# A change to a kernel

A Trainium2 kernel in raw Bass for eight cores. Each change is traced through the code before it is run; then its result is given, and at the end why.

## The inputs

From the reference program:

~~~python
D_MODEL = 1024
BATCH = 8
SEQ = 2048
DEPTH = 2
DEC_BATCH = 128
DEC_SEQ = 1
PAST_LEN = 16384
PAGE_SIZE = 128
N_MIXERS = 2
N_POOL_LAYERS = (DEPTH + N_MIXERS - 1) // N_MIXERS
N_CONV_LAYERS = DEPTH // N_MIXERS
POOL_WINDOWS = (2, 4, 8, 16)
N_POOL_GROUPS = len(POOL_WINDOWS)
POOL_GROUP = D_MODEL // N_POOL_GROUPS
POOL_STATE = max(POOL_WINDOWS) - 1
CONV_WIDTH = 3
CONV_STATE = CONV_WIDTH - 1
D_CONV = D_MODEL
D_FF = 4 * D_MODEL
N_MEM = 256
MEM_HEADS = 4
MEM_HEAD_DIM = D_MODEL // MEM_HEADS
EPS = 1e-6
kernel_name = "hybrid_pool_shortconv_memxattn_step"
def setup_inputs(seed: int = 0) -> dict:
    key = jax.random.key(seed)
    ks = jax.random.split(key, 24)
    f32 = jnp.float32
    nrm = lambda k, shape, s: jax.random.normal(k, shape, f32) * s
    gain = lambda k, shape: 1.0 + 0.05 * jax.random.normal(k, shape, f32)
    mem_shape = (DEPTH, DEC_BATCH, N_MEM, MEM_HEADS, MEM_HEAD_DIM)
    return {
        "x_prompt": nrm(ks[0], (BATCH, SEQ, D_MODEL), 1.0),
        "x_sample": nrm(ks[1], (DEC_BATCH, DEC_SEQ, D_MODEL), 1.0),
        "state_pool": nrm(ks[2], (N_POOL_LAYERS, DEC_BATCH, POOL_STATE, D_MODEL), 1.0),
        "state_conv": nrm(ks[3], (N_CONV_LAYERS, DEC_BATCH, CONV_STATE, D_CONV), 1.0),
        "cache_mem_k": nrm(ks[4], mem_shape, 1.0),
        "cache_mem_v": nrm(ks[5], mem_shape, 1.0),
        "mem_prompt": nrm(ks[6], (BATCH, N_MEM, D_MODEL), 1.0),
        "g_mix": gain(ks[7], (DEPTH, D_MODEL)),
        "g_attn": gain(ks[8], (DEPTH, D_MODEL)),
        "g_mem": gain(ks[9], (DEPTH, D_MODEL)),
        "g_ffn": gain(ks[10], (DEPTH, D_MODEL)),
        "g_final": gain(ks[11], (D_MODEL,)),
        "w_pool": nrm(ks[12], (N_POOL_LAYERS, N_POOL_GROUPS, POOL_GROUP, POOL_GROUP), POOL_GROUP ** -0.5),
        "pool_scale": 0.5 + 0.1 * jax.random.normal(ks[13], (N_POOL_LAYERS, D_MODEL), f32),
        "w_conv_in": nrm(ks[14], (N_CONV_LAYERS, D_MODEL, 3 * D_CONV), D_MODEL ** -0.5),
        "w_conv": nrm(ks[15], (N_CONV_LAYERS, CONV_WIDTH, D_CONV), CONV_WIDTH ** -0.5),
        "w_conv_out": nrm(ks[16], (N_CONV_LAYERS, D_CONV, D_MODEL), D_CONV ** -0.5),
        "w_q": nrm(ks[17], (DEPTH, D_MODEL, D_MODEL), D_MODEL ** -0.5),
        "w_kv": nrm(ks[18], (DEPTH, D_MODEL, 2 * D_MODEL), D_MODEL ** -0.5),
        "w_o": nrm(ks[19], (DEPTH, D_MODEL, D_MODEL), D_MODEL ** -0.5),
        "w_up": nrm(ks[20], (DEPTH, D_MODEL, D_FF), D_MODEL ** -0.5),
        "w_down": nrm(ks[21], (DEPTH, D_FF, D_MODEL), D_FF ** -0.5),
    }
~~~

## The kernel

This version passes the check below. Parts that the changes do not touch are left out, as marked.

~~~python
import contextlib
from bisect import bisect_right
import numpy as np
import concourse.bass as bass
import concourse.mybir as mybir
from concourse.bass_utils import run_bass_kernel_spmd
F32 = mybir.dt.float32
BF16 = mybir.dt.bfloat16
AF = mybir.ActivationFunctionType
ALU = mybir.AluOpType
AX = mybir.AxisListType
PE, ACT, DVE, POOL, SP = "pe", "act", "dve", "pool", "sp"
NCORES = 8
D = 1024
NCH = 8
SEQ = 2048
NS = 16
NTOK = SEQ + NS
NMEM = 256
EPS = 1e-6
PSB = 1 << 24
MEM_BYTES = 212736
TILES = [(0, 416, 416, 0), (416, 416, 416, 0), (832, 416, 416, 0), (1248, 416, 416, 0), (1664, 400, 384, 16)]
NT = len(TILES)
TW = 416
R_MIX, R_ATTN, R_MEM, R_FFN, R_FINAL, R_PSCALE, R_WCONV = 0, 2, 4, 6, 8, 9, 10
NGV = 13
NBC = 4 * 160 + 4 * 48
TAIL = 128
POOL_WINDOWS = (2, 4, 8, 16)
N_ATT_S = (7, 8)
NQC = 4
class V:
    __slots__ = ("ap", "ivs", "excl")
    def __init__(self, ap, ivs, excl=False):
        self.ap, self.ivs, self.excl = ap, ivs, excl
class Op:
    __slots__ = ("eng", "kind", "fn", "chan", "idx", "sig", "val", "cwaits", "dwaits")
class Seg:
    __slots__ = ("w", "rc", "rd")
    def __init__(self):
        self.w, self.rc, self.rd = None, {}, []
    def copy(self):
        s = Seg()
        s.w, s.rc, s.rd = self.w, dict(self.rc), list(self.rd)
        return s
class Tracker:
    def __init__(self):
        self.bounds = [0, 1 << 40]
        self.segs = [Seg()]
    def _split(self, x):
        i = bisect_right(self.bounds, x) - 1
        if self.bounds[i] == x:
            return i
        self.bounds.insert(i + 1, x)
        self.segs.insert(i + 1, self.segs[i].copy())
        return i + 1
# ... lines 58 to 72 left out
class Prog:
    def __init__(self):
        self.q = {e: [] for e in (PE, ACT, DVE, POOL, SP)}
        self.tr = Tracker()
        self.chan_count = {}
        self.last = {}
    def add(self, eng, kind, fn, reads, writes, chan=None, after=()):
        op = Op()
        op.eng, op.kind, op.fn, op.chan = eng, kind, fn, chan
# ... lines 82 to 84 left out
        for v in reads:
            for lo, hi in v.ivs:
                self.tr.access(lo, hi, op, v.excl, deps)
        for v in writes:
            for lo, hi in v.ivs:
                self.tr.access(lo, hi, op, True, deps)
        deps.update(after)
        deps.discard(op)
        cw, dw = {}, {}
# ... lines 94 to 110 left out
def _prod(xs):
    r = 1
    for x in xs:
        r *= x
    return r
def build_program():
    nc = bass.Bass("TRN2", target_bir_lowering=False)
    P = Prog()
    def din(name, shape):
        return nc.dram_tensor(name, list(shape), F32, kind="ExternalInput").ap()
    def dout(name, shape):
        return nc.dram_tensor(name, list(shape), F32, kind="ExternalOutput").ap()
# ... lines 123 to 149 left out
    q_d = nc.dram_tensor("qrows", [2, NQC, NS, D], BF16, kind="Internal").ap()
    memn_d = nc.dram_tensor("memn1", [128, NCH * NMEM], BF16, kind="Internal").ap()
    es = contextlib.ExitStack()
    MEM = es.enter_context(nc.sbuf_tensor("MEM", [128, MEM_BYTES // 2], BF16))
    PS = es.enter_context(nc.psum_tensor("PS", [128, 8, 512], F32))
    def DV(ap):
        return V(ap, [])
    class T:
        def __init__(self, off, dt, shape):
            assert off % 4 == 0
            self.off, self.dt, self.shape = off, dt, tuple(shape)
            self.esz = 4 if dt == F32 else 2
            n = _prod(shape)
# ... lines 163 to 173 left out
            for d in reversed(shape):
                st.append(s)
                s *= d
            self.strides = tuple(reversed(st))
        def __call__(self, *idx, p=None):
            idx = list(idx) + [slice(None)] * (len(self.shape) - len(idx))
            rng = []
            for i, d in zip(idx, self.shape):
                if isinstance(i, int):
                    rng.append((i, i + 1))
                else:
# ... lines 185 to 187 left out
                    rng.append((a, b))
            key = (slice(None) if p is None else slice(p[0], p[1]),) + tuple(idx)
            ap = self.ap[key]
            k = len(self.shape)
            while k > 1 and rng[k - 1] == (0, self.shape[k - 1]):
                k -= 1
            ivs = []
            def rec(dim, base):
                if dim == k - 1:
                    a, b = rng[dim]
                    lo = base + a * self.strides[dim]
                    hi = base + b * self.strides[dim]
                    ivs.append((self.off + lo * self.esz, self.off + hi * self.esz))
                    return
                for i in range(rng[dim][0], rng[dim][1]):
                    rec(dim + 1, base + i * self.strides[dim])
            rec(0, 0)
            return V(ap, ivs)
    def sl(a, b):
        return slice(a, b)
    def PSv(bank, a, b, m=128):
        return V(PS[0:m, bank, a:b], [(PSB + bank * 2048, PSB + (bank + 1) * 2048)], excl=True)
    def PSr(bank, pat, m=128, **kw):
        return V(PS[0:m, bank, :].rearrange(pat, **kw), [(PSB + bank * 2048, PSB + (bank + 1) * 2048)], excl=True)
    def PSr2(bank):
        return V(PS[:, bank, 0:NCH * NS].rearrange("p (c b) -> p c b", c=NCH), PSv(bank, 0, 1).ivs, True)
    bank_ctr = [0]
    bank_mod = [7]
    def nxt():
        b = bank_ctr[0] % bank_mod[0]
        bank_ctr[0] += 1
        return b
    top = [0]
    def palloc(dt, shape):
        t = T(top[0], dt, shape)
        top[0] += (t.nbytes + 63) // 64 * 64
        return t
    X = palloc(F32, [NCH, NTOK])
# ... lines 226 to 228 left out
    SLOT = [palloc(BF16, [NCH, D]) for _ in range(3)]
    IDF = palloc(F32, [128])
    IDB = palloc(BF16, [128])
    ONESB = palloc(BF16, [128])
    G = palloc(F32, [NCH, 16])
    HALO = palloc(F32, [NCH, 2])
    SS = palloc(F32, [4, 8])
    PBZ = [palloc(BF16, [8, NS]) for _ in range(2)]
    QS = palloc(BF16, [D])
    OB = T(QS.off, BF16, [256])
    RDS = palloc(F32, [1])
    OTS = palloc(BF16, [NCH, NS])
    PALL = T(OTS.off, BF16, [8, NS])
    SCR0 = top[0]
    SLOT += [palloc(BF16, [NCH, D]) for _ in range(2)]
    SCRB = top[0]
    SCR_BYTES = MEM_BYTES - SCR0
    class Scratch:
        def __init__(self, at=SCR0):
            self.top = at
        def alloc(self, dt, shape):
            t = T(self.top, dt, shape)
            self.top += (t.nbytes + 63) // 64 * 64
            assert self.top <= MEM_BYTES, ("scratch overflow", self.top - SCR0, SCR_BYTES)
            return t
    def mm(out, lhsT, rhs, start, stop):
        P.add(PE, "c", lambda e, o=out.ap, l=lhsT.ap, r=rhs.ap: e.matmul(out=o, lhsT=l, rhs=r, start=start, stop=stop),
              [lhsT, rhs], [out])
    def mmx(out, lhsT, rhs, start, stop, is_transpose=False):
        P.add(PE, "c", lambda e, o=out.ap, l=lhsT.ap, r=rhs.ap: e.matmul(out=o, lhsT=l, rhs=r, start=start, stop=stop,
                                                                   is_transpose=is_transpose, skip_group_check=True),
              [lhsT, rhs], [out])
    def tp(out, in_, ident):
        P.add(PE, "c", lambda e, o=out.ap, i=in_.ap, d=ident.ap: e.transpose(out=o, in_=i, identity=d), [in_, ident], [out])
    def dot(out, in0, in1, acc):
        P.add(DVE, "c", lambda e, o=out.ap, a=in0.ap, b=in1.ap, c=acc.ap: e.scalar_tensor_tensor(
            out=o, in0=a, scalar=1.0, in1=b, op0=ALU.mult, op1=ALU.mult, accum_out=c), [in0, in1], [acc])
    def sumsq(out, in_, acc):
        P.add(ACT, "c", lambda e, o=out.ap, i=in_.ap, a=acc.ap: e.activation(out=o, in_=i, func=AF.Square, accum_out=a), [in_], [out, acc])
    def recip(out, in_):
        P.add(DVE, "c", lambda e, o=out.ap, i=in_.ap: e.reciprocal(out=o, in_=i), [in_], [out])
    def act(out, in_, func, scale=1.0, bias=0.0):
        rd = [in_]
        sc = scale
        if isinstance(scale, V):
            rd.append(scale)
            sc = scale.ap
        P.add(ACT, "c", lambda e, o=out.ap, i=in_.ap: e.activation(out=o, in_=i, func=func, bias=bias, scale=sc), rd, [out])
    def stt(out, in0, scalar, in1, op0, op1, eng=DVE):
        rd = [in0, in1]
        sc = scalar
        if isinstance(scalar, V):
            rd.append(scalar)
            sc = scalar.ap
        P.add(eng, "c", lambda e, o=out.ap, a=in0.ap, b=in1.ap: e.scalar_tensor_tensor(out=o, in0=a, scalar=sc, in1=b, op0=op0, op1=op1),
              rd, [out])
    def tt(out, in0, in1, op, eng=DVE):
        P.add(eng, "c", lambda e, o=out.ap, a=in0.ap, b=in1.ap: e.tensor_tensor(out=o, in0=a, in1=b, op=op), [in0, in1], [out])
    def tsc(out, in0, s1, op0, eng=DVE):
        rd = [in0]
        sc = s1
        if isinstance(s1, V):
            rd.append(s1)
            sc = s1.ap
        P.add(eng, "c", lambda e, o=out.ap, a=in0.ap: e.tensor_scalar(out=o, in0=a, scalar1=sc, scalar2=None, op0=op0), rd, [out])
    def cp(out, in_, eng=DVE):
        if eng == ACT:
            P.add(ACT, "c", lambda e, o=out.ap, i=in_.ap: e.copy(out=o, in_=i), [in_], [out])
        else:
            P.add(eng, "c", lambda e, o=out.ap, i=in_.ap: e.tensor_copy(out=o, in_=i), [in_], [out])
    def red(out, in_, eng=DVE):
        P.add(eng, "c", lambda e, o=out.ap, i=in_.ap: e.tensor_reduce(out=o, in_=i, axis=AX.X, op=ALU.add), [in_], [out])
    def memset(out, val, eng=DVE):
        P.add(eng, "c", lambda e, o=out.ap: e.memset(o, val), [], [out])
    def dma(q, out, in_, chan, after=()):
        return P.add(q, "d", lambda e, o=out.ap, i=in_.ap: e.dma_start(out=o, in_=i), [in_], [out], chan=chan, after=after)
    evac_ctr = [0]
    def evac_eng():
        evac_ctr[0] += 1
        return ACT if evac_ctr[0] % 2 else DVE
    def wsrc_sq(ap2d):
        return ap2d.rearrange("(kc p) e -> p kc e", p=128)
# ... lines 311 to 325 left out
    def claim(name, at=None):
        i = slot_free.pop(0) if at is None else at
        if at is not None:
            slot_free.remove(at)
        slot_of[name] = i
        return SLOT[i]
    def free(*names):
        for name in names:
            slot_free.append(slot_of.pop(name))
    USLOT = [T(U3OFF + i * NCH * D * 2, BF16, [NCH, D]) for i in range(2)]
    def load_u(name, i):
        dma(POOL, USLOT[i](), DV(wsrc_sq(wsrc[name])), f"wu{i}")
        return USLOT[i]
    def load(name, at=None):
        t = claim(name, at)
        dma(POOL, t(), DV(wsrc_sq(wsrc[name])), f"w{slot_of[name]}")
    pieces = []
    def load_slowly(name):
        pieces.extend((name, kc) for kc in range(NCH))
    def trickle():
        if pieces:
            name, kc = pieces.pop(0)
            if kc == 0:
                claim(name)
            dma(POOL, W(name)(kc), DV(wsrc_sq(wsrc[name])[:, kc, :]), f"w{slot_of[name]}")
    def W(name):
        return SLOT[slot_of[name]]
    dma(SP, IDF(), DV(ident_d), "ci")
    memset(ONESB(), 1.0)
    memset(HALO(), 0.0)
    BUF = [T(SCRB + i * NCH * TW * 2, BF16, [NCH, TW]) for i in range(4)]
    def norm_a(ti, U, n=None, parts=1):
        c0 = TILES[ti][0]
        n = n or TILES[ti][1]
        w = NCH // parts
        for a in range(0, NCH, w):
            act(U(sl(a, a + w), sl(0, n)), X(sl(a, a + w), sl(c0, c0 + n)), AF.Square)
    def norm_b(ti, grow, U, RSTD, n=None):
        norm_r(ti, U, RSTD, n)
        norm_s(ti, grow, U, RSTD, n)
    def norm_p(ti, U, RSTD, n=None):
        n = n or TILES[ti][1]
        bk = nxt()
        for i in range(2):
            for h in range(4):
                mmx(V(PS[32 * h:32 * h + 32, bk, 0:n], PSv(bk, 0, 1).ivs, True), ONESB(sl(0, 32)), U(4 * i + h, sl(0, n)), i == 0, i == 1)
        hi, lo = [T(RSTD.off + i * n * 2, BF16, [n]) for i in range(2)]
        cp(hi(), PSv(bk, 0, n), eng=ACT)
        tt(lo(), PSv(bk, 0, n), hi(), ALU.subtract)
    def norm_r(ti, U, RSTD, n=None):
        n = n or TILES[ti][1]
        bk = nxt()
        for i in range(2):
            mm(PSv(bk, 0, n), ONESB(), T(RSTD.off + i * n * 2, BF16, [n])(), i == 0, i == 1)
        act(PSv(bk, 0, n), PSv(bk, 0, n), AF.Ln, scale=1.0 / (32 * D), bias=EPS)
        act(RSTD(sl(0, n)), PSv(bk, 0, n), AF.Exp, scale=-0.5)
    def norm_s(ti, grow, U, RSTD, n=None, cs=range(NCH)):
        c0 = TILES[ti][0]
        n = n or TILES[ti][1]
        for c in cs:
            stt(U(c, sl(0, n)), X(c, sl(c0, c0 + n)), G(c, sl(grow, grow + 1)), RSTD(sl(0, n)), ALU.mult, ALU.mult)
# ... lines 387 to 389 left out
    def project(Wt, memn, dst, st, od, k, chan):
        bk = nxt()
        for j in range(2):
            c = 2 * k + j
            for kc in range(NCH):
                mm(PSv(bk, j * NMEM, (j + 1) * NMEM), Wt(kc, sl(c * 128, (c + 1) * 128)), memn(kc), kc == 0, kc == NCH - 1)
        cp(st(), PSv(bk, 0, 2 * NMEM), eng=ACT)
        cp(dst, V(st.ap.rearrange("p (j n) -> p j n", j=2), st().ivs), eng=DVE)
        dma(SP, DV(od[2 * k * 128:(2 * k + 2) * 128, :].rearrange("(j p) n -> p j n", p=128)),
            V(st.ap.rearrange("p (j n) -> p j n", j=2), st().ivs), chan)
    def prelude():
        bank_mod[0] = 8
        su = Scratch(U3OFF)
        MEMN = su.alloc(BF16, [NCH, NMEM])
        SQJ = su.alloc(BF16, [D])
        TR = su.alloc(BF16, [NCH, NMEM])
        ST = [su.alloc(F32, [512]) for _ in range(3)]
        PLB = [su.alloc(BF16, [NCH, 128]) for _ in range(2)]
        WQT = [su.alloc(BF16, [NCH, 128]) for _ in range(2)]
        UTM = [su.alloc(BF16, [D]) for _ in range(2)]
# ... lines 410 to 412 left out
        XSR, UCB = b1.alloc(F32, [D]), b1.alloc(BF16, [D])
        UF = T(BUF[2].off, F32, [D])
        SCB = T(BUF[3].off, F32, [4, 256])
        STB = [b3.alloc(BF16, [D]) for _ in range(2)]
        UTM += [b3.alloc(BF16, [D]), T(BUF[2].off + UF.nbytes, BF16, [D])]
        PLS = b3.alloc(BF16, [NCH, NS])
        assert b3.top <= BUF[3].off + BUF[3].nbytes and b1.top <= BUF[1].off + BUF[1].nbytes
        STAT = T(SCRB + 4 * NCH * TW * 2, F32, [3, 20])
        SK, SQ_, SV, SO, SQK = [claim(nm) for nm in ("wk0", "wq0", "wv0", "wo0", "wqk0")]
        sv = Scratch(SV.off)
        XB = [sv.alloc(F32, [D]) for _ in range(4)]
        XB = XB[0:2] + [T(BUF[i].off, F32, [D]) for i in range(3)] + XB[2:4]
        NXB = len(XB)
        so = Scratch(SO.off)
        BANDS = so.alloc(BF16, [NBC])
        WP = so.alloc(BF16, [2, 4, 256])
        WPS = so.alloc(BF16, [2, 4, 256])
        GBC = so.alloc(F32, [D])
        MEMN1 = T(GBC.off, BF16, [NCH, NMEM])
        sk = Scratch(SQK.off)
        MR = [sk.alloc(F32, [D]) for _ in range(2)]
        WPF = [sk.alloc(F32, [4, 256]) for _ in range(2)]
        def st_(row, i, p=None):
            return STAT(row, sl(i, i + 1), p=p)
        def xrow(tb):
            return XB[tb % NXB]()
        def xload(tb):
            dma(SP, xrow(tb), DV(x_d[tb * 128:(tb + 1) * 128, :]), f"x{tb % NXB}")
        def rstd(i, p=None):
            act(st_(1, i, p), st_(0, i, p), AF.Ln, scale=1.0 / D, bias=EPS)
            act(st_(2, i, p), st_(1, i, p), AF.Exp, scale=-0.5)
        memset(STAT(), 1.0)
        act(st_(0, 19), st_(0, 18), AF.Exp)
        xload(0)
        dma(SP, GV2(p=(0, NGV)), DV(gv_d), "c")
        xload(1)
        dma(POOL, BANDS(), DV(bands_d), "wp")
        for cc in range(2):
            dma(POOL, WPF[cc](), DV(wpool_d[cc].rearrange("p (g e) -> p g e", g=4)), "wpf")
        dma(POOL, SCB(), DV(gv_d[R_PSCALE:R_PSCALE + 1, :].broadcast_to([128, D])), "wpf")
        xload(2)
        xload(3)
        for nb in range(2):
            dma(SP, MR[nb](), DV(mem_d[nb * 128:(nb + 1) * 128, :]), "mr")
        for tb in range(4, NXB):
            xload(tb)
        cp(IDB(), IDF())
        def gains():
            bk = nxt()
            for c in range(NCH):
                tp(PSv(bk, c * 16, c * 16 + NGV), GV2(sl(c * 128, (c + 1) * 128), p=(0, NGV)), V(IDF.ap[0:NGV, 0:NGV], IDF().ivs))
            cp(G(sl(0, NCH), sl(0, NGV)), V(PS[:, bk, 0:128].rearrange("p (c r) -> p c r", c=NCH)[:, :, 0:NGV], PSv(bk, 0, 1).ivs, True))
        def poolw():
            for cc in range(2):
                for g in range(4):
                    stt(WP(cc, g), WPF[cc](g), G(2 * g + cc, sl(R_MIX, R_MIX + 1)), SCB(g), ALU.mult, ALU.mult)
        def weights():
            dma(POOL, SK(), DV(wsrc_sq(wsrc["wk0"])), f"w{slot_of['wk0']}", after=(P.last[ACT],))
        def poolws():
            for cc in range(2):
                tt(WPS(cc), WPF[cc](), SCB(), ALU.mult, eng=POOL)
            dma(POOL, SQ_(), DV(wsrc_sq(wsrc["wq0"])), f"w{slot_of['wq0']}")
            for i in range(2):
                dma(POOL, STB[i](p=(0, 120)), DV(spool_d[i * 120:(i + 1) * 120, :]), "stb")
        def stA(tb):
            u = UTM[tb % 4]
            sumsq(u(), xrow(tb), st_(0, tb))
            rstd(tb)
            tsc(u(), xrow(tb), st_(2, tb), ALU.mult)
        def last_rows():
            tb = 15
            pr = (96, 128)
            stt(UF(p=pr), XB[tb % NXB](p=pr), st_(2, tb, pr), GBC(p=pr), ALU.mult, ALU.mult)
            dma(SP, DV(npp_d), UF(p=(113, 128)), "uf")
        def stB(tb):
            bks = [nxt(), nxt()]
# ... lines 489 to 502 left out
        def stC(tb):
# ... lines 504 to 519 left out
            if tb == 11:
                dma(SP, GBC(), DV(gv_d[R_MIX:R_MIX + 1, :].broadcast_to([128, D])), "gbc")
                dma(SP, XSR(p=(0, NS)), DV(xs_d), "xsr")
            if tb == 15:
                last_rows()
                dma(POOL, SV(), DV(wsrc_sq(wsrc["wv0"])), f"w{slot_of['wv0']}")
        def mem_stats():
            for nb in range(2):
                sumsq(SQJ(), MR[nb](), st_(0, 16 + nb))
                rstd(16 + nb)
                tsc(MR[nb](), MR[nb](), st_(2, 16 + nb), ALU.mult)
        def mem_turn(half):
# ... lines 532 to 544 left out
            if half == 1:
                spill.append(dma(SP, DV(memn_d), V(MEMN1.ap.rearrange("p c n -> p (c n)"), MEMN1().ivs), "spill"))
        st_ctr = [0]
        def kv(name, od, k):
            i = st_ctr[0] % 3
            st_ctr[0] += 1
            project(W(name), MEMN, TR(sl(2 * k, 2 * k + 2)), ST[i], od[0], k, f"rst{i}")
        def wq_turn(dc):
            wt = WQT[dc % 2]
            for half in range(2):
                bk = nxt()
                for j in range(4):
                    c = half * 4 + j
                    mm(PSv(bk, j * 128, (j + 1) * 128), W("wq0")(dc, sl(c * 128, (c + 1) * 128)), IDB(), True, True)
                cp(wt(sl(half * 4, half * 4 + 4)), PSr(bk, "p (j t) -> p j t", j=4), eng=evac_eng())
        def foldk(dc):
            wt = WQT[dc % 2]
            for hp in range(2):
                bk = nxt()
                for hh in range(2):
                    for j in range(2):
                        c = 4 * hp + 2 * hh + j
                        mm(PSv(bk, hh * 256, (hh + 1) * 256), wt(c), TR(c), j == 0, j == 1)
                cp(SQK(dc, sl(hp * 512, (hp + 1) * 512)), PSv(bk, 0, 512), eng=evac_eng())
        def foldv(h, nb):
            for half in range(2):
                bk = nxt()
                for j in range(2):
                    c = 2 * h + j
                    mm(PSv(bk, 0, 512), TR(c, sl(nb * 128, (nb + 1) * 128)), W("wo0")(c, sl(half * 512, (half + 1) * 512)), j == 0, j == 1)
                cp(W("vwo0")(2 * h + nb, sl(half * 512, (half + 1) * 512)), PSv(bk, 0, 512), eng=evac_eng())
        P16 = (0, NS)
        def samples_a():
            bk = nxt()
            for c in range(NCH):
                tp(PSv(bk, c * 16, c * 16 + 16), XSR(sl(c * 128, (c + 1) * 128), p=P16), V(IDF.ap[0:NS, 0:NS], IDF().ivs))
            cp(X(sl(0, NCH), sl(SEQ, NTOK)), V(PS[:, bk, 0:128].rearrange("p (c r) -> p c r", c=NCH), PSv(bk, 0, 1).ivs, True))
            sumsq(UCB(p=P16), XSR(p=P16), st_(0, 18, P16))
            rstd(18, P16)
            stt(XSR(p=P16), XSR(p=P16), st_(2, 18, P16), GBC(p=P16), ALU.mult, ALU.mult)
            cp(UCB(p=P16), XSR(p=P16))
            dma(SP, DV(nps_d[:, 14, :]), XSR(p=P16), "ucf")
        def samples_b():
            bk = nxt()
            for c in range(NCH):
                wi = c // 2
                sb = 640 + wi * 48
                out = PSv(bk, c * 16, c * 16 + 16)
                mm(out, STB[0](sl(c * 128, (c + 1) * 128), p=(0, 120)), BANDS(sl(sb, sb + 16), p=(0, 120)), True, False)
                mm(out, STB[1](sl(c * 128, (c + 1) * 128), p=(0, 120)), BANDS(sl(sb + 16, sb + 32), p=(0, 120)), False, False)
                mm(out, UCB(sl(c * 128, (c + 1) * 128), p=P16), BANDS(sl(sb + 32, sb + 48), p=P16), False, True)
            cp(PLS(), V(PS[:, bk, 0:128].rearrange("p (c b) -> p c b", c=NCH), PSv(bk, 0, 1).ivs, True), eng=ACT)
        def samples_c():
            bk = nxt()
            for g in range(4):
                for j in range(2):
                    ec = 2 * g + j
                    for cc in range(2):
                        mm(PSv(bk, ec * 16, ec * 16 + 16), WPS(cc, g, sl(j * 128, (j + 1) * 128)), PLS(2 * g + cc), cc == 0, cc == 1)
            xv = X(sl(0, NCH), sl(SEQ, NTOK))
            tt(xv, V(PS[:, bk, 0:128].rearrange("p (c b) -> p c b", c=NCH), PSv(bk, 0, 1).ivs, True), xv, ALU.add)
            dma(POOL, SO(), DV(wsrc_sq(wsrc["wo0"])), f"w{slot_of['wo0']}")
        extra = {s: [] for s in range(20)}
# ... lines 608 to 613 left out
        for k in range(4):
            extra[13 + k].append(lambda k=k: kv("wk0", mk_d, k))
        extra[11].append(lambda: norm_a(0, BUF[0], parts=2))
        extra[12].append(lambda: norm_p(0, BUF[0], RSTDE))
# ... lines 618 to 633 left out
        for dc in range(NCH):
# ... lines 635 to 641 left out
            if dc == 5:
                samples_c()
        late.extend(lambda k=k: kv("wv0", mv_d, k) for k in range(4))
        late.extend(lambda h=h, nb=nb: foldv(h, nb) for h in range(4) for nb in range(2))
    RSTDE = T(U3OFF + U3_BYTES - TW * 4, F32, [TW])
    RSTDQ = T(QS.off, F32, [TW])
    SEQS = [[0, 4, 1, 2, 3]] * 2
    def first_norm(l, RSTD):
        norm_b(SEQS[l][0], R_ATTN + l, BUF[0], RSTD)
    def kv1_fill():
        TRK = T(BUF[1].off, BF16, [NCH, NMEM])
        TRV = [T(BUF[1].off + TRK.nbytes, BF16, [4, NMEM]), T(QS.off, BF16, [4, NMEM])]
# ... lines 654 to 656 left out
        def begin():
            load("wk1")
            s = Scratch(claim("kvx").off)
            mem["n"] = s.alloc(BF16, [NCH, NMEM])
            mem["st"] = [s.alloc(F32, [512]) for _ in range(2)]
            n = mem["n"]
            dma(SP, V(n.ap.rearrange("p c n -> p (c n)"), n().ivs), DV(memn_d), "memn", after=tuple(spill))
        def kv(name, od, dst, k):
            project(W(name), mem["n"], dst[k // 2](sl(k % 2 * 2, k % 2 * 2 + 2)), mem["st"][k % 2], od[1], k, f"kst{k % 2}")
        def foldk(dc):
            for hp in range(2):
                bk = nxt()
                for hh in range(2):
                    for j in range(2):
                        c = 4 * hp + 2 * hh + j
                        mm(PSv(bk, hh * 256, (hh + 1) * 256), W("wqT1")(c, sl(dc * 128, (dc + 1) * 128)), TRK(c), j == 0, j == 1)
                cp(W("wqk1")(dc, sl(hp * 512, (hp + 1) * 512)), PSv(bk, 0, 512), eng=evac_eng())
        def foldv(h, nb):
            for half in range(2):
                bk = nxt()
                for j in range(2):
                    c = 2 * h + j
                    mm(PSv(bk, 0, 512), TRV[c // 4](c % 4, sl(nb * 128, (nb + 1) * 128)),
                       W("wo1")(c, sl(half * 512, (half + 1) * 512)), j == 0, j == 1)
                cp(W("vwo1")(2 * h + nb, sl(half * 512, (half + 1) * 512)), PSv(bk, 0, 512), eng=evac_eng())
        def swap(old, new):
            free(old)
            load(new)
        def need_slot(fn):
            fn.need = True
            return fn
        trk = [T(TRK.off + hf * 4 * NMEM * 2, BF16, [4, NMEM]) for hf in range(2)]
        items.append(begin)
        items += [None] * 7
        items += [lambda k=k: kv("wk1", mk_d, trk, k) for k in range(4)]
        items.append(lambda: swap("wk1", "wv1"))
        items += [None] * 6
        items += [lambda k=k: kv("wv1", mv_d, TRV, k) for k in range(4)]
        items.append(lambda: swap("wv1", "wqT1"))
        items += [None] * 3
        def mid_k():
            free("kvx")
            claim("wqk1")
        items.append(mid_k)
        items += [None] * 4
        items += [lambda dc=dc: foldk(dc) for dc in range(NCH)]
        items.append(lambda: swap("wqT1", "wo1"))
        items.append(need_slot(lambda: claim("vwo1")))
        items += [None] * 4
        items += [lambda h=h, nb=nb: foldv(h, nb) for h in range(4) for nb in range(2)]
        items.append(lambda: swap("wo1", "cin_b"))
        return items
    conv = {}
    CUT = [BUF[1], BUF[0]]
    def conv_nA(ti):
        norm_a(ti, CUT[ti % 2], parts=2)
    def conv_nP(ti):
        norm_p(ti, CUT[ti % 2], RSTDQ)
    def conv_nB(ti):
        norm_b(ti, R_MIX + 1, CUT[ti % 2], RSTDQ)
    def conv_begin():
        bank_mod[0] = 8
        s2 = Scratch(claim("convx").off)
        conv["gate"] = [s2.alloc(BF16, [NCH, TW]), BUF[2]]
        conv["ch"] = [s2.alloc(F32, [2 + TW]) for _ in range(2)]
        conv["sct"] = s2.alloc(F32, [NCH, NS, 2])
        conv["nc"] = s2.alloc(F32, [NCH, 2 + NS])
        conv["stg"] = s2.alloc(F32, [D])
        assert s2.top <= W("convx").off + W("convx").nbytes
        g = Scratch(BUF[3].off)
        conv["gc"] = [g.alloc(F32, [TW]) for _ in range(2)]
        conv["acc"] = [g.alloc(F32, [TW]) for _ in range(2)]
    def conv_state():
        STG, SCT = conv["stg"], conv["sct"]
        dma(SP, STG(p=(0, 32)), DV(sconv_d), "stg0")
        dma(SP, DV(ncs_d[:, 0, :]), DV(sconv_d.rearrange("(b j) d -> b j d", j=2)[:, 1, :]), "d2d")
    def conv_state2():
        STG, SCT = conv["stg"], conv["sct"]
        bk = nxt()
        for c in range(NCH):
            tp(PSv(bk, c * 32, (c + 1) * 32), STG(sl(c * 128, (c + 1) * 128), p=(0, 32)), V(IDF.ap[0:32, 0:32], IDF().ivs))
        cp(SCT(), V(PS[:, bk, 0:256].rearrange("p (c b j) -> p c b j", c=NCH, b=NS), PSv(bk, 0, 1).ivs, True))
    def conv_in(ti, mid):
        c0, n, npmt, ns = TILES[ti]
        last = ti == NT - 1
        ut, gate = CUT[ti % 2], conv["gate"][ti % 2]
        CH, GC, ACC, SCT = conv["ch"], conv["gc"], conv["acc"], conv["sct"]
        Wb, Wc, Wh = W("cin_b"), conv["cin_c"], conv["cin_h"]
        for c in range(NCH):
            k = c % 2
            bb, bc_, bh = nxt(), nxt(), nxt()
            for bkx, Wt in ((bc_, Wc), (bh, Wh), (bb, Wb)):
                for kc in range(NCH):
                    mm(PSv(bkx, 0, n), Wt(kc, sl(c * 128, (c + 1) * 128)), ut(kc, sl(0, n)), kc == 0, kc == NCH - 1)
            cp(GC[k](sl(0, n)), PSv(bc_, 0, n), eng=ACT)
            cp(CH[k](sl(0, 2)), HALO(c))
            tt(CH[k](sl(2, 2 + n)), PSv(bh, 0, n), GC[k](sl(0, n)), ALU.mult)
            act(ACC[k](sl(0, n)), CH[k](sl(2, 2 + n)), AF.Copy, scale=G(c, sl(R_WCONV + 2, R_WCONV + 3)))
            stt(ACC[k](sl(0, npmt)), CH[k](sl(1, 1 + npmt)), G(c, sl(R_WCONV + 1, R_WCONV + 2)), ACC[k](sl(0, npmt)),
                ALU.mult, ALU.add)
            stt(ACC[k](sl(0, npmt)), CH[k](sl(0, npmt)), G(c, sl(R_WCONV + 0, R_WCONV + 1)), ACC[k](sl(0, npmt)),
                ALU.mult, ALU.add)
            if last:
                for j in range(2):
                    stt(ACC[k](sl(npmt, n)), SCT(c, sl(0, NS), 1 - j), G(c, sl(R_WCONV + 1 - j, R_WCONV + 2 - j)),
                        ACC[k](sl(npmt, n)), ALU.mult, ALU.add)
                cp(conv["nc"](c), CH[k](sl(npmt, npmt + 2 + NS)))
            else:
                cp(HALO(c), CH[k](sl(npmt, npmt + 2)))
            tt(gate(c, sl(0, n)), PSv(bb, 0, n), ACC[k](sl(0, n)), ALU.mult)
            mid(c)
    def conv_out(ti):
        c0, n, npmt, ns = TILES[ti]
        Wco, gate = W("cout"), conv["gate"][ti % 2]
        for ec in range(NCH):
            bk = nxt()
            for kc in range(NCH):
                mm(PSv(bk, 0, n), Wco(kc, sl(ec * 128, (ec + 1) * 128)), gate(kc, sl(0, n)), kc == 0, kc == NCH - 1)
            tt(X(ec, sl(c0, c0 + n)), PSv(bk, 0, n), X(ec, sl(c0, c0 + n)), ALU.add)
    def conv_phase():
        conv_begin()
        for ti in range(NT):
            def mid(c, ti=ti):
                if c == 0 and ti:
                    conv_out(ti - 1)
                if ti == 0 and c == 2:
                    conv_state()
                if ti == 1 and c == 1:
                    conv_state2()
                if c == 1 and ti == NT - 1:
                    norm_a(SEQS[1][0], BUF[0], parts=2)
                if c == 2 and 0 < ti < NT - 1:
                    conv_nA(ti + 1)
                if c == (0 if ti == 0 else 2 if ti == NT - 1 else 3):
                    if ti == NT - 1:
                        norm_p(SEQS[1][0], BUF[0], RSTDQ)
                    else:
                        conv_nP(ti + 1)
                if c == (2 if ti == 0 else 3 if ti == NT - 1 else 5):
                    first_norm(1, RSTDQ) if ti == NT - 1 else conv_nB(ti + 1)
            conv_in(ti, mid)
        free("cin_b")
        load("wq1")
    def conv_tail():
        conv_out(NT - 1)
        free("cout")
        load_slowly("up1_0")
    def conv_tail2():
        STG, NCV = conv["stg"], conv["nc"]
        bks = [nxt(), nxt()]
        for c in range(NCH):
            tp(PSv(bks[c // 4], (c % 4) * 128, (c % 4 + 1) * 128, m=2 + NS), NCV(c), IDF())
        for hf in range(2):
            cp(STG(sl(hf * 512, (hf + 1) * 512), p=(0, 2 + NS)), PSv(bks[hf], 0, 512, m=2 + NS), eng=evac_eng())
        dma(SP, DV(ncp_d), STG(p=(0, 2)), "stg0")
        dma(SP, DV(ncs_d[:, 1, :]), STG(p=(2, 2 + NS)), "stg0")
        free("convx")
        load_slowly("dn1_0")
    def attn_phase(l, fill=()):
        bank_ctr[0] = bank_ctr[0] % 8 % 7
        bank_mod[0] = 7
        su = Scratch(U3OFF)
        KSU = [su.alloc(F32, [D]) for _ in range(4)]
        VSU = [su.alloc(BF16, [2, D]) for _ in range(2)]
        RD = [su.alloc(F32, [TW]) for _ in range(2)]
        RSTD = T(RSTDE.off, F32, [TW])
        assert su.top <= RSTD.off
        WQK, VWO = W(f"wqk{l}"), W(f"vwo{l}")
        KSA = [T(WQK.off + i * 4096, F32, [D]) for i in range(4)]
        qst = []
        QBU = [T(QS.off, BF16, [D]), T(U3OFF + 4 * 4096 + 2 * 4160 + 2 * TW * 4, BF16, [D])]
        assert QBU[1].off + QBU[1].nbytes <= RSTDE.off and su.top <= QBU[1].off
        QBA = [QBU[0], T(VWO.off + 2 * 4160, BF16, [D])]
        VSA = [T(VWO.off + i * 4160, BF16, [2, D]) for i in range(2)]
        WOS = T(WQK.off, BF16, [NCH, D])
        s2 = Scratch(SCRB)
        BT = [s2.alloc(BF16, [NCH, TW]) for _ in range(2)]
        PT = [s2.alloc(BF16, [NCH, TW]) for _ in range(2)]
        RSTDM = T(BT[0].off, F32, [TW])
        R = [T(BT[0].off + (i + 1) * TW * 4, F32, [TW]) for i in range(3)]
        H = [PT[1], PT[0]]
        HS = s2.alloc(BF16, [NCH, NS])
        seq = SEQS[l]
        n_last = TILES[NT - 1][1]
        n_att = N_ATT_S[l]
        OBK = 7
        def stage(b):
            return (KSU, VSU, "u") if b < n_att else (KSA, VSA, "a")
        def N2a(k):
            norm_a(seq[k], BT[k % 2])
        def N2p(k):
            norm_p(seq[k], BT[k % 2], RSTD)
        def N2b(k):
            norm_b(seq[k], R_ATTN + l, BT[k % 2], RSTD)
        def QSAMP():
            Wq = W(f"wq{l}")
            npmt = TILES[NT - 1][2]
            for hf in range(2):
                bk = nxt()
                for kc in range(NCH):
                    mm(PSv(bk, 0, 512, m=NS), BT[1](kc, sl(npmt, npmt + NS)), Wq(kc, sl(hf * 512, (hf + 1) * 512)), kc == 0, kc == NCH - 1)
                cp(QS(sl(hf * 512, (hf + 1) * 512), p=(0, NS)), PSv(bk, 0, 512, m=NS), eng=ACT)
            for r in range(NQC):
                qst.append(dma(SP, DV(q_d[l, r]), QS(p=(0, NS)), "qst"))
            SDQ(0)
            free(f"wq{l}")
            load_slowly(f"up{l}_1" if l else "up0_0")
        def S(k, mid):
            n = TILES[seq[k]][2]
            ut, pt = BT[k % 2], PT[k % 2]
            def den(h):
                bd = nxt()
                for x in range(2):
                    mm(PSv(bd, 0, n), ONESB(), pt(2 * h + x, sl(0, n)), x == 0, x == 1)
                act(PSv(bd, 0, n), PSv(bd, 0, n), AF.Ln)
                act(RD[h % 2](sl(0, n)), PSv(bd, 0, n), AF.Exp, scale=-1.0)
                for x in range(2):
                    tt(pt(2 * h + x, sl(0, n)), pt(2 * h + x, sl(0, n)), RD[h % 2](sl(0, n)), ALU.mult)
            for m in range(NCH):
                bk = nxt()
                for kc in range(NCH):
                    mm(PSv(bk, 0, n), WQK(kc, sl(m * 128, (m + 1) * 128)), ut(kc, sl(0, n)), kc == 0, kc == NCH - 1)
                act(pt(m, sl(0, n)), PSv(bk, 0, n), AF.Exp, scale=1.0 / 16.0)
                if m % 2 == 1 and m > 1:
                    den(m // 2 - 1)
                mid(m)
            return lambda: den(3)
        def O(k, mid):
            c0, _, n, _ = TILES[seq[k]]
            pt = PT[k % 2]
            for ec in range(NCH):
                bk = nxt()
                for m in range(NCH):
                    mm(PSv(bk, 0, n), VWO(m, sl(ec * 128, (ec + 1) * 128)), pt(m, sl(0, n)), m == 0, m == NCH - 1)
                tt(X(ec, sl(c0, c0 + n)), PSv(bk, 0, n), X(ec, sl(c0, c0 + n)), ALU.add)
                mid(ec)
        def SDK(b):
            KS, _, nm = stage(b)
            for x in range(2):
                i = (2 * b + x) % 4
                dma(SP, KS[i](), DV(ck_d[l, b, x * 128:(x + 1) * 128, :]), f"k{nm}{i}")
        def SDQ(b):
            w = 128 // NQC
            for r in range(NQC):
                dma(SP, (QBU if b < n_att else QBA)[b % 2](p=(r * w, (r + 1) * w)), DV(q_d[l, r, b:b + 1, :].broadcast_to([w, D])), f"qb{b % 2}", after=tuple(qst))
        def SDV(b):
            _, VS, nm = stage(b)
            v = VS[b % 2]
            for x in range(2):
                dma(POOL, v(x), DV(cv_d[l, b, x * 128:(x + 1) * 128, :]), f"v{nm}{b % 2}")
        def SA(b):
            KS, _, _ = stage(b)
            qb = (QBU if b < n_att else QBA)[b % 2]
            for x in range(2):
                for h in range(4):
                    kv = KS[(2 * b + x) % 4](sl(h * 256, (h + 1) * 256))
                    dot(kv, kv, qb(sl(h * 256, (h + 1) * 256)), SS(b % 4, sl(x * 4 + h, x * 4 + h + 1)))
            memset(PBZ[b % 2](), 0.0, eng=POOL)
        def SE(b):
            act(PBZ[b % 2](sl(0, 8), b), SS(b % 4), AF.Exp, scale=1.0 / 16.0)
            act(PALL(sl(0, 8), b), SS(b % 4), AF.Exp, scale=1.0 / 16.0)
        def SB(b):
            _, VS, _ = stage(b)
            for x in range(2):
                for h in range(4):
                    mmx(V(PS[32 * h:32 * h + NS, OBK, 0:256], PSv(OBK, 0, 1).ivs, True), PBZ[b % 2](x * 4 + h),
                        VS[b % 2](x, sl(h * 256, (h + 1) * 256)), b == 0 and x == 0, b == NS - 1 and x == 1)
        def sample(b):
            last = n_att - 1 if b < n_att else NS - 1
            if b not in (0, n_att):
                SB(b - 1)
            if b < last:
                SDK(b + 1)
                SDV(b + 1)
                SDQ(b + 1)
            SA(b)
        def fin_a():
            bk = nxt()
            for x in range(2):
                for h in range(4):
                    mmx(V(PS[32 * h:32 * h + NS, bk, 0:1], PSv(bk, 0, 1).ivs, True), PALL(x * 4 + h), ONESB(sl(0, 1)), x == 0, x == 1)
            for h in range(4):
                p = (32 * h, 32 * h + NS)
                pv = lambda a, b_: V(PS[p[0]:p[1], OBK, a:b_], PSv(OBK, 0, 1).ivs, True)
                recip(RDS(p=p), V(PS[p[0]:p[1], bk, 0:1], PSv(bk, 0, 1).ivs, True))
                tsc(OB(p=p), pv(0, 256), RDS(p=p), ALU.mult)
        def fin_b():
            for h in range(4):
                p = (32 * h, 32 * h + NS)
                bk = nxt()
                for j in range(2):
                    mm(PSv(bk, j * NS, (j + 1) * NS), OB(sl(j * 128, (j + 1) * 128), p=p),
                       V(IDB.ap[p[0]:p[1], p[0]:p[1]], IDB().ivs), True, True)
                cp(OTS(sl(2 * h, 2 * h + 2)), V(PS[:, bk, 0:2 * NS].rearrange("p (j b) -> p j b", j=2), PSv(bk, 0, 1).ivs, True),
                   eng=evac_eng())
        XSM = X(sl(0, NCH), sl(SEQ, NTOK))
        def small(Wt, rhs):
            bk = nxt()
            for ec in range(NCH):
                for kc in range(NCH):
                    mm(PSv(bk, ec * NS, (ec + 1) * NS), Wt(kc, sl(ec * 128, (ec + 1) * 128)), rhs(kc), kc == 0, kc == NCH - 1)
            return bk
        def fin_c():
            tt(XSM, PSr2(small(WOS, OTS)), XSM, ALU.add)
            act(HS(), XSM, AF.Square)
        U4 = U3[NT - 1]
        npm = TILES[NT - 1][2]
        def fin_n():
            bk = nxt()
            for c in range(NCH):
                mm(PSv(bk, 0, NS), ONESB(), HS(c), c == 0, c == NCH - 1)
            act(PSv(bk, 0, NS), PSv(bk, 0, NS), AF.Ln, scale=1.0 / D, bias=EPS)
            act(RSTDM(sl(0, NS)), PSv(bk, 0, NS), AF.Exp, scale=-0.5)
            for c in range(NCH):
                stt(U4(c, sl(npm, npm + NS)), X(c, sl(SEQ, NTOK)), G(c, sl(R_FFN + l, R_FFN + l + 1)), RSTDM(sl(0, NS)), ALU.mult, ALU.mult)
        def mini_a():
            bk = small(W(f"up{l}_0"), lambda kc: U4(kc, sl(npm, npm + NS)))
            r = R[0](sl(0, NCH * NS))
            act(r, PSv(bk, 0, NCH * NS), AF.Relu)
            tt(HS(), V(R[0].ap[:, 0:NCH * NS].rearrange("p (c b) -> p c b", c=NCH), r.ivs),
               V(R[0].ap[:, 0:NCH * NS].rearrange("p (c b) -> p c b", c=NCH), r.ivs), ALU.mult)
        def mini_b():
            tt(XSM, PSr2(small(W(f"dn{l}_0"), HS)), XSM, ALU.add)
        rc = [0]
        def N3a(ti):
            norm_a(ti, BT[1] if ti == 0 else U3[ti], TILES[ti][2])
        def N3p(ti):
            norm_p(ti, BT[1] if ti == 0 else U3[ti], RSTDM if ti > 1 else RSTD, TILES[ti][2])
        def N3b(ti):
            norm_b(ti, R_FFN + l, BT[1] if ti == 0 else U3[ti], RSTDM if ti > 1 else RSTD, TILES[ti][2])
        def stA(q, ti, j, mid=None):
            c0, n, npmt, ns = TILES[ti]
            n = npmt if q == 0 else n
            Wu = W(f"up{l}_{q}")
            h = H[j % 2]
            u = BT[1] if q == 0 and ti == 0 else U3[ti]
            for fc in range(NCH):
                bk = nxt()
                for kc in range(NCH):
                    mm(PSv(bk, 0, n), Wu(kc, sl(fc * 128, (fc + 1) * 128)), u(kc, sl(0, n)), kc == 0, kc == NCH - 1)
                r = R[rc[0] % 3]
                rc[0] += 1
                act(r(sl(0, n)), PSv(bk, 0, n), AF.Relu)
                if q == 0:
                    act(h(fc, sl(0, n)), r(sl(0, n)), AF.Square)
                else:
                    tt(h(fc, sl(0, n)), r(sl(0, n)), r(sl(0, n)), ALU.mult)
                if mid is not None:
                    mid(fc)
        def stB(q, ti, j, mid=None, cols=None):
            c0, n, npmt, ns = TILES[ti]
            n = npmt if q == 0 else n
            a0, a1 = cols or (0, n)
            Wd = W(f"dn{l}_{q}")
            h = H[j % 2]
            for ec in range(NCH):
                bk = nxt()
                for fc in range(NCH):
                    mm(PSv(bk, 0, a1 - a0), Wd(fc, sl(ec * 128, (ec + 1) * 128)), h(fc, sl(a0, a1)), fc == 0, fc == NCH - 1)
                tt(X(ec, sl(c0 + a0, c0 + a1)), PSv(bk, 0, a1 - a0), X(ec, sl(c0 + a0, c0 + a1)), ALU.add)
                if summed[0] is not None:
                    summed[0](ec)
                if mid is not None:
                    mid(ec)
        if l == 1:
            SDK(0)
            SDV(0)
        def pre_of(b, first):
            return (lambda: SE(b - 1)) if b > first else None
        todo = [(pre_of(b, 0), lambda b=b: sample(b)) for b in range(n_att)]
        todo.append((pre_of(n_att, 0), lambda: SB(n_att - 1)))
        def step():
            if todo:
                todo.pop(0)[1]()
        def pre():
            if todo and todo[0][0] is not None:
                todo[0][0]()
        for k in range(NT):
            def mid_s(m, k=k):
                if m % 2 and k:
                    trickle()
                if l == 0 and (k == 1 or k == 0 and m > 3):
                    late.pop(0)()
                if k == 0:
                    if l == 1 and m == 1:
                        conv_tail()
                    if m == 1:
                        N2a(1)
                    if m == 3:
                        N2p(1)
                    if m == 5:
                        N2b(1)
                    if l == 1 and m == 6:
                        conv_tail2()
                    return
                if k == 1 and m == 0:
                    N2p(2)
                if k == 1 and m == 2:
                    N2b(2)
                if l == 0 and k == 1:
                    return
                if m == 3:
                    pre()
                if m == 5:
                    step()
            if k == 1:
                QSAMP()
                den3()
                if l == 0:
                    free("wv0")
                    load_slowly("dn0_0")
            den3 = S(k, mid_s)
            if l == 0 and k == 1:
                free("wo0")
                load_slowly("up0_1")
                SDK(0)
                SDV(0)
            if k + 2 < NT:
                N2a(k + 2)
            elif k + 2 == NT:
                N3a(0)
            if k > 0:
                def mid_k(ec, k=k, den3=den3):
                    if ec == 0:
                        den3()
                    if ec % 2 == 0:
                        trickle()
                    if ec == 1:
                        pre()
                    if ec == 3:
                        step()
                    if k < NT - 1:
                        if ec == 4:
                            N2p(k + 2) if k + 2 < NT else N3p(0)
                        if ec == 7:
                            N2b(k + 2) if k + 2 < NT else N3b(0)
                O(k - 1, mid_k)
        SDK(n_att)
        def mid_o(ec):
            if ec == 0:
                N3a(1)
            if ec % 2 == 0:
                trickle()
            if ec == 1:
                pre()
            if ec == 3:
                step()
            if ec == 4:
                N3p(1)
            if ec == 6:
                N3b(1)
        O(NT - 1, mid_o)
        assert not todo and not pieces
        SDV(n_att)
        SDQ(n_att)
        yield
        todo = [(pre_of(b, n_att), lambda b=b: sample(b)) for b in range(n_att, NS)]
        def last_k():
            SB(NS - 1)
            free(f"vwo{l}")
            load(f"dn{l}_1")
            dma(POOL, WOS(), DV(wsrc_sq(wo_d[l])), "wos")
            if l == 0:
                dma(SP, DV(nps_d[:, 0:14, :]), DV(spool_d.rearrange("(b j) d -> b j d", j=15)[:, 1:15, :]), "d2d")
        def settle():
            mini_b()
            free(f"wqk{l}", f"up{l}_0", f"dn{l}_0")
            load(f"up{l}_2")
        todo.append((pre_of(NS, n_att), last_k))
        todo += [(None, f) for f in (fin_a, fin_b, fin_c, fin_n, mini_a, settle)]
        items = [(q, ti) for q in range(4) for ti in range(NT)]
        def mid_m(c):
            if c == 1:
                pre()
            if c == 3:
                step()
            if (c in (1, 4, 6) or pace or l == 1 and c == 3 and len(fill) > 2) and not todo and fill:
                f = fill[0]
                if not (hasattr(f, "need") and not slot_free):
                    fill.pop(0)
                    if f is not None:
                        f()
# ... lines 1139 to 1166 left out
    def finish_phase():
        OUT, RST = [], []
# ... lines 1169 to 1172 left out
        ctr = [0]
        def store(a, b, out, k, cuts, qs=(SP, SP)):
            m = min(b, SEQ)
            for o_d, u0, u1, o0, nm in ((y_d, a, m, 0, "y"), (ys_d, max(a, SEQ) - SEQ, b - SEQ, max(a, SEQ), "ys")):
                if u1 > u0:
                    t0 = max(o0 - a, 0)
                    for i, (c0, c1) in enumerate(cuts if nm == "y" else [(0, NCH)]):
                        dma(qs[(nm != "y" or i) % 2], DV(o_d.rearrange("(c p) t -> p c t", p=128)[:, c0:c1, u0:u1]),
                            out(sl(c0, c1), sl(t0, t0 + u1 - u0)), f"{nm}{k}{c0}")
        def block(a, b, SQ):
# ... lines 1183 to 1185 left out
            RS = RST[k]
            out = OUT[k] if n == TW else T(OUT[k].off, F32, [NCH, n])
            def sq(c):
                if c % 2:
                    act(SQ(sl(c - 1, c + 1)), X(sl(c - 1, c + 1), sl(a, b)), AF.Square)
            def scale(cs):
                for c in cs:
                    stt(out(c), X(c, sl(a, b)), G(c, sl(R_FINAL, R_FINAL + 1)), RS(sl(0, n)), ALU.mult, ALU.mult)
                if len(cs) == 2:
                    store(a, b, out, k, [(cs[0], cs[1] + 1)])
                else:
                    store(a, b, out, k, [(0, 4), (4, 8)], (SP, ACT))
            return sq, lambda: norm_p(0, SQ, RS, n), lambda: norm_r(0, SQ, RS, n), scale, RS
        def tile(ti):
            sq, p, r, scale, _ = block(TILES[ti][0], TILES[ti][0] + TILES[ti][1], U3[ti])
            return sq, [p, None, r] + [lambda c=c: scale((c, c + 1)) for c in range(0, NCH, 2)]
        def rest():
            t0, n = TILES[NT - 1][0], TILES[NT - 1][1]
            sq, p, r, scale, _ = block(t0 + TAIL, t0 + n, T(U3[NT - 1].off, BF16, [NCH, n - TAIL]))
            return sq, [p, None, None, r], lambda: scale(range(NCH))
        def last():
            t0 = TILES[NT - 1][0]
            SQ = T(U3[NT - 1].off + NCH * (TILES[NT - 1][1] - TAIL) * 2, BF16, [NCH, TAIL])
            sq, _, _, scale, RS = block(t0, t0 + TAIL, SQ)
            def stat():
                bk = nxt()
                for c in range(NCH):
                    mm(PSv(bk, 0, TAIL), ONESB(), SQ(c), c == 0, c == NCH - 1)
                act(PSv(bk, 0, TAIL), PSv(bk, 0, TAIL), AF.Ln, scale=1.0 / D, bias=EPS)
                act(RS(sl(0, TAIL)), PSv(bk, 0, TAIL), AF.Exp, scale=-0.5)
            return sq, stat, lambda: scale(range(NCH))
# ... lines 1217 to 1251 left out
    sems = {e: es.enter_context(nc.semaphore(f"s_{e}")) for e in (PE, ACT, DVE, POOL)}
    chans = {c: es.enter_context(nc.semaphore(f"c_{c}")) for c in P.chan_count}
    for e in (PE, ACT, DVE, POOL, SP):
        cnt = 0
        for op in P.q[e]:
# ... lines 1257 to 1259 left out
    def emit(name, e):
        known = {}
        for op in P.q[name]:
# ... lines 1263 to 1275 left out
            elif op.sig:
                ins.then_inc(sems[name], 1)
        if name == SP:
            for ch, cnt in P.chan_count.items():
                if known.get(("c", ch), 0) < cnt * 16:
                    e.wait_ge(chans[ch], cnt * 16)
    with nc.Block() as block:
        @block.tensor
        def _(e):
            emit(PE, e)
        @block.scalar
        def _(e):
            emit(ACT, e)
        @block.vector
        def _(e):
            emit(DVE, e)
        @block.gpsimd
        def _(e):
            emit(POOL, e)
        @block.sync
        def _(e):
            emit(SP, e)
    es.close()
    stats = {k: len(v) for k, v in P.q.items()}
    return nc, stats
_CACHE = {}
# ... lines 1302 to 1364 left out
~~~

## The check

Each version is built for the chip and then run in the instruction-level simulator with its race detector on. The run must end, and the outputs must be finite and agree with the reference within bounds. A version can fail by a data race, a semaphore race, a deadlock, NaN or inf, wrong values, a read of memory that it has not written, or a refusal by the build. The simulator fills memory that was never written with NaN and refuses most reads of bytes that still belong to an earlier tile. The race detector takes semaphore waits and drains, with what follows from them, as order. Queue order serves between TensorE's matmuls and transposes, except in the row-tile case below; on another engine it does not order a compute instruction's write after an earlier compute instruction's read, whatever the distance. It also counts as data races, when nothing orders them, two engines on one PSUM bank and 32-partition quadrant, reads included; two matmuls from different row tiles of one tiling mode into one bank and quadrant; and two Pool instructions in which different Q7 cores both read or both write the same 16 partitions, the cores being counted from each operand's start partition. A wait on an engine's compute instruction covers its earlier compute instructions. Most reads of SBUF or PSUM bytes last written under another tensor's name are refused, padding included.

## Change 1, to the kernel above

~~~diff
--- before.py
+++ after.py
@@ -897,8 +897,10 @@
                 dma(SP, KS[i](), DV(ck_d[l, b, x * 128:(x + 1) * 128, :]), f"k{nm}{i}")
         def SDQ(b):
             w = 128 // NQC
+            qb = (QBU if b < n_att else QBA)[b % 2]
             for r in range(NQC):
-                dma(SP, (QBU if b < n_att else QBA)[b % 2](p=(r * w, (r + 1) * w)), DV(q_d[l, r, b:b + 1, :].broadcast_to([w, D])), f"qb{b % 2}", after=tuple(qst))
+                out = V(qb.ap[r * w:(r + 1) * w], [] if r else qb().ivs)
+                dma(SP, out, DV(q_d[l, r, b:b + 1, :].broadcast_to([w, D])), f"qb{b % 2}", after=tuple(qst))
         def SDV(b):
             _, VS, nm = stage(b)
             v = VS[b % 2]
~~~

### Trace

1. The single hunk is in `SDQ(b)`. `qb` is now picked once, by the same expression as before. The four DMAs on SP keep their source, channel `qb{b % 2}` and `after=tuple(qst)`. Destinations are still partitions 0-32, 32-64, 64-96 and 96-128 (`w = 128 // NQC` = 32). Only r = 0 now carries `qb().ivs`; r = 1, 2, 3 carry an empty interval list.

2. Operand legality. `qb.ap[r * w:(r + 1) * w]` on an AP of 128 by 1024 gives [32, 1024], which `__call__` formed with `key = (slice(p[0], p[1]),) + idx`. `R[0].ap[:, 0:NCH * NS]` and `IDF.ap[0:NGV, 0:NGV]` slice the same attribute. Destination and source are both bf16 [32, 1024], so there is no cast on SP. An empty list makes `for lo, hi in v.ivs` run zero times, as with `DV`. Shapes and bytes are unchanged.

3. What the tracker loses. Intervals in `rec` come from free-dimension offsets only; `p` does not enter. Each of the four DMAs therefore used to claim the same 2048 bytes, so r = 1 depended on r = 0 by write after write. Now r = 0 claims those bytes on every partition, and the other three claim nothing. Their write-after-write order was not needed, since the partition ranges are disjoint.

4. Can r = 1..3 overwrite `qb` while an older `SA` still reads it? For b = 2, r = 0 writes QBU[0], which the dots of `SA(0)` read. Those readers are in the tracker, so SP waits for DVE before issuing r = 0. The Trainium skill's DMA page says semaphore waits happen on the issuing sequencer before dispatch. The later three come after that wait on SP, so they cannot be issued earlier. This uses issue after a wait, not DMA completion order.

5. First trip: `SDQ(0)` writes over QS while the four `qst` DMAs read QS. All four r carry `after=tuple(qst)`, and r = 0 also meets the QS readers through its intervals. Closed for every partition. At b = 8 (l = 1, `n_att` = 8) QBA[0] is QBU[0] again, last read by `SA(6)`. At b = 9 QBA[1] lies in VWO, whose matmul readers r = 0 meets by its full row intervals; the same SP wait covers the rest.

6. Can `SA(b)` read partitions 32-127 before they land? The dots now depend on r = 0 only, in channel terms. If the wait were for r = 0's own count, 16 above the previous total, the other three would be unordered. The lines turning a DMA dependency into a value (94 to 110 of `add`) are left out.

7. Printed uses constrain that value. `MR[0]` and `MR[1]` are sent back to back on `mr` with disjoint intervals, then `sumsq(SQJ(), MR[nb](), ...)` reads `MR[0]` alone first. `SDV` likewise sends `v(0)` and `v(1)` on one channel, and `SB` reads x = 0 first. The DMA page warns that with two DMAs in flight on one semaphore, a wait for the first's 16 can be filled by the second. Such a wait would have been caught in the passing version, unless `add` serialises each channel in unseen lines. `Prog` keeps `chan_count`; a wait for the channel total at the time of `add` agrees with these uses.

8. Under that reading: `sample(b)` adds `SDQ(b + 1)` on the other parity, then `SA(b)`. For b = 0, channel qb0 holds four DMAs, and the dot waits for 64. For b = 2 it waits for 128; for the eighth use of that parity in a layer, 512 above the layer's start. No DMA of the next batch on that parity is added before `SA(b)`, so 64 per batch means all four landed.

9. Semaphore race: four DMAs now fly together on one channel. The removed waits at 16, 32 and 48 were those of r = 1..3, so none sits mid-batch. The next batch on that channel starts after DVE has waited for the total and SP has waited for DVE, directly or through another engine. Increments of two batches do not mix.

10. Later owners of these bytes (among them `OB`, `TRV` and a reloaded VWO slot) meet the `SA` readers in the tracker or follow an owner that did, and those dots come after the full count. No new cycle arises, as dependencies were only removed.

11. Forecast: a pass. The riskiest access is the dot's read of partitions 32-127, closed by the channel-total wait that the `mr` and `SDV` uses imply. The residual risk is a per-DMA value in the unseen lines.

Verdict before the run: it passes the check (chance of passing: 80 in 100).

### Result

The version passed the check. It also gave the right result on a Trainium2 chip.

## Why change 1 passed

A near version failed with a data race:

~~~text
RaceCondition: Single-core race (core 0)
WRITE(MEM) without proper synchronization with prior op READ(MEM) which is PE instruction #1769, but this WRITE is only synchronized with PE instructions through #1761. The current op is SDMA packets on HWDGE queue of SP (qSPDynamicHW) engines 0,1,2,3,4,5,6,7,8,9,10,11,12,13,14,15 (#81 on engine 0).
Prior Instruction I-2073 :  PE Matmult out=[dt.float32@PS_set:[[4096, 128], [1, 416]]] in=[dt.bfloat16@MEM_set+101248:[[106368, 128], [1, 416]], dt.bfloat16@MEM_set+54144:[[106368, 128], [1, 128]]] start_tensor_calc=False stop_tensor_calc=False tile_size=(128, 128) tile_position=(0, 0) 
[cut]
~~~

From that version to this one:

~~~diff
--- before.py
+++ after.py
@@ -900,6 +900,6 @@
             qb = (QBU if b < n_att else QBA)[b % 2]
             for r in range(NQC):
-                own = qb(sl(r * D // NQC, (r + 1) * D // NQC)).ivs
-                dma(SP, V(qb.ap[r * w:(r + 1) * w], own), DV(q_d[l, r, b:b + 1, :].broadcast_to([w, D])), f"qb{b % 2}", after=tuple(qst))
+                out = V(qb.ap[r * w:(r + 1) * w], [] if r else qb().ivs)
+                dma(SP, out, DV(q_d[l, r, b:b + 1, :].broadcast_to([w, D])), f"qb{b % 2}", after=tuple(qst))
         def SDV(b):
             _, VS, nm = stage(b)
@@ -913,5 +913,5 @@
                 for h in range(4):
                     kv = KS[(2 * b + x) % 4](sl(h * 256, (h + 1) * 256))
-                    dot(kv, kv, V(qb(sl(h * 256, (h + 1) * 256)).ap, qb().ivs), SS(b % 4, sl(x * 4 + h, x * 4 + h + 1)))
+                    dot(kv, kv, qb(sl(h * 256, (h + 1) * 256)), SS(b % 4, sl(x * 4 + h, x * 4 + h + 1)))
             memset(PBZ[b % 2](), 0.0, eng=POOL)
         def SE(b):
~~~

The easiest break was the reuse of bytes that other engines still read. `QBA[1]` is `T(VWO.off + 2 * 4160, BF16, [D])`, inside the weights that `O` reads on PE. Now r = 0 claims all 2048 bytes through `qb().ivs`, so SP waits for every earlier reader. The Trainium skill's DMA page puts that wait on the issuing sequencer, so r = 1 to 3, later on SP, are issued after it.

The near version gave r only a quarter of the columns, `qb(sl(r * D // NQC, ...)).ivs`, while its DMA writes all 1024 columns of 32 partitions. The message fits in numbers: MEM's row of 106368 elements, less the printed allocations, puts `SLOT[0]` at 49664 and `PT[0]` at 99584. The operands 101248 and 54144 are then `pt` row 4 and `VWO` row 4, columns 384 to 512, so ec = 3, m = 4. Quarter 0 covers columns 64 to 320 of that row, last read at ec = 2. The next ec is eight matmuls later, exactly 1761 to 1769. Likely this is r = 0 of `SDQ(7)` in layer 0, after `O(NT - 1, mid_o)`.

The deciding rule comes from the code: where a DMA writes SBUF bytes that earlier instructions use, a claim must cover those bytes, or an earlier claim on the queue must, with no reader or writer of them added since, or the order must be given by `after=` or follow from another wait on that queue.

The trace in hindsight. The forecast was right. Step 4 decided it: r = 0 claims the whole row and its wait holds back the three later DMAs on SP. Step 5 applies this to `VWO`, the place where the near version raced, but takes b = 9; in layer 0, with seven batches first, b = 7 already uses `QBA[1]`. The counts 64, 128 and 512 hold. Steps 6 to 9 rest on the left-out part of `add`: that a dot which meets only r = 0 waits for all four was inferred from `mr` and `SDV`. The pass, in the simulator and on the chip, supports that inference; the unseen line itself remains unprinted.

To carry over. When a tracked DMA is split by partition but the tracker knows only column bytes, check that the first piece on the queue claims every byte the group overwrites, and that readers wait for all pieces.
